# A change to a kernel

A Trainium2 kernel in Tile. Each change is traced through the code before it is run; then its result is given, and at the end why.

## The inputs

From the reference program:

~~~python
D_MODEL = 1024
BATCH = 1
SEQ = 2048
DEPTH = 1
GRID_W = 64
HEAD_DIM = 64
NA_HEADS = D_MODEL // 256
NA_WIDTH = NA_HEADS * HEAD_DIM
NA_KR_MAX = 8
NA_KC = 16
MLA_HEADS = D_MODEL // 128
MLA_NOPE = 64
MLA_ROPE = 32
MLA_V = 64
MLA_Q_RANK = 384
MLA_KV_RANK = 256
MLA_WIDTH = MLA_HEADS * MLA_V
ROPE_THETA = 10000.0
Q_BLOCK = 128
CONV_WIDTH = D_MODEL // 4
CONV_K = 3
D_MIX = NA_WIDTH + MLA_WIDTH + CONV_WIDTH
D_IN = 3 * NA_WIDTH + MLA_Q_RANK + MLA_KV_RANK + MLA_ROPE + 3 * CONV_WIDTH
OUT_GROUPS = D_MIX // HEAD_DIM
D_FF = -(-8 * D_MODEL // (3 * 256)) * 256
EPS = 1e-6
kernel_name = 'hybrid_na_mla_shortconv_encoder'
_drawn_inputs = setup_inputs
def setup_inputs(seed: int = 0) -> dict:
    key = jax.random.key(seed)
    ks = jax.random.split(key, 24)
    f32 = jnp.float32
    def dense(k, shape, fan_in, mult=1.0):
        return jax.random.normal(k, shape, f32) * (mult * fan_in ** -0.5)
    def gain(k, shape):
        return 1.0 + 0.05 * jax.random.normal(k, shape, f32)
    def small(k, shape, s):
        return s * jax.random.normal(k, shape, f32)
    L = DEPTH
    return {
        'x': jax.random.normal(ks[0], (BATCH, SEQ, D_MODEL), f32),
        'c': jax.random.normal(ks[1], (BATCH, D_MODEL), f32),
        'positions': jnp.broadcast_to(jnp.arange(SEQ, dtype=jnp.int32), (BATCH, SEQ)),
        'norm1_g': gain(ks[2], (L, D_MODEL)),
        'norm2_g': gain(ks[3], (L, D_MODEL)),
        'w_ada': dense(ks[4], (L, D_MODEL, 6 * D_MODEL), D_MODEL, 0.5),
        'b_ada': small(ks[5], (L, 6 * D_MODEL), 0.02),
        'w_in': dense(ks[6], (L, D_MODEL, D_IN), D_MODEL),
        'na_q_g': gain(ks[7], (L, HEAD_DIM)),
        'na_k_g': gain(ks[8], (L, HEAD_DIM)),
        'na_rpb': small(ks[9], (L, NA_HEADS, 2 * NA_KR_MAX - 1, 2 * NA_KC - 1), 0.05),
        'mla_q_a_g': gain(ks[10], (L, MLA_Q_RANK)),
        'mla_kv_a_g': gain(ks[11], (L, MLA_KV_RANK)),
        'mla_w_uq': dense(ks[12], (L, MLA_Q_RANK, MLA_HEADS * (MLA_NOPE + MLA_ROPE)), MLA_Q_RANK),
        'mla_w_ukv': dense(ks[13], (L, MLA_KV_RANK, MLA_HEADS * (MLA_NOPE + MLA_V)), MLA_KV_RANK),
        'mla_qn_g': gain(ks[14], (L, MLA_NOPE)),
        'mla_kn_g': gain(ks[15], (L, MLA_NOPE)),
        'mla_qr_g': gain(ks[16], (L, MLA_ROPE)),
        'mla_kr_g': gain(ks[17], (L, MLA_ROPE)),
        'conv_w': dense(ks[18], (L, CONV_K, CONV_WIDTH), CONV_K),
        'conv_b': small(ks[19], (L, CONV_WIDTH), 0.02),
        'out_norm_g': gain(ks[20], (L, D_MIX)),
        'w_out': dense(ks[21], (L, D_MIX, D_MODEL), D_MIX),
        'w_gu': dense(ks[22], (L, D_MODEL, 2 * D_FF), D_MODEL),
        'w_down': dense(ks[23], (L, D_FF, D_MODEL), D_FF),
    }
def setup_inputs(seed=0):
    import zlib
    import numpy as np
    out = dict(_drawn_inputs(seed))
    spreads = {}
    factors = {'norm1_g': 3.715,
     'norm2_g': 4.034,
     'na_q_g': 8.0,
     'na_k_g': 8.0,
     'na_rpb': 8.0,
     'mla_q_a_g': 8.0,
     'mla_kv_a_g': 5.076,
     'mla_qn_g': 8.0,
     'mla_kn_g': 8.0,
     'mla_qr_g': 8.0,
     'mla_kr_g': 8.0,
     'conv_b': 64.0,
     'out_norm_g': 4.079}
    for name, (base, spread) in spreads.items():
        noise = np.random.default_rng([zlib.crc32(name.encode()), seed]).standard_normal(out[name].shape)
        drawn = base * np.exp(spread * noise) if base else spread * noise
        out[name] = __import__('jax').numpy.asarray(drawn.astype(out[name].dtype))
    for name, factor in factors.items():
        out[name] = (out[name] * factor).astype(out[name].dtype)
    return out
~~~

## The kernel

This version passes the check below. Parts that the changes do not touch are left out, as marked.

~~~python
import math
from collections import deque
from contextlib import ExitStack
from functools import partial
import numpy as np
import concourse.bass as bass
import concourse.tile as tile
from concourse import mybir
from concourse.masks import make_identity
from concourse._compat import with_exitstack
F32 = mybir.dt.float32
F32R = mybir.dt.float32r
# ... lines 13 to 16 left out
AX = mybir.AxisListType
# ... lines 18 to 20 left out
P = 128
T = 2048
D = 1024
KD = D // P
CH = 512
NCH = T // CH
NTT = CH // P
HD = 64
NAH = 4
MH = 8
NOPE = 64
ROPE = 32
QKD = NOPE + ROPE
QR = 384
KVR = 256
FF = 2816
NFF = FF // P
EPS = 1e-6
GW = 64
# ... lines 40 to 55 left out
RWIN = [(0, 11), (4, 15), (12, 15), (20, 12)]
CWIN = [(0, 24), (8, 32), (24, 32), (40, 24)]
# ... lines 58 to 68 left out
def encoder_trunk(ctx: ExitStack, tc: tile.TileContext, x, cols, pos, inv, rg, ind, sel, b_ada, w_ada, w_adat, crow, w_in, w_conv3,
                  nbias, w_uq, w_ukv, w_out, w_gu, w_down, out, dbg=None):
    nc = tc.nc
    v, s, g, pe = nc.vector, nc.scalar, nc.gpsimd, nc.tensor
    dma = nc.sync.dma_start
    const = ctx.enter_context(tc.tile_pool(name="const", bufs=1))
    dram = ctx.enter_context(tc.tile_pool(name="dram", bufs=1, space=DRAM))
# ... lines 76 to 82 stand in the diff
    knh, knl = scratch([MH * NOPE, T], "knh"), scratch([MH * NOPE, T], "knl")
    krh, krl = scratch([ROPE + 1, T], "krh"), scratch([ROPE, T], "krl")
    vd = scratch([T, MH * HD], "vd")
    nqh, nql = scratch([NAH * HD, T], "nqh"), scratch([NAH * HD, T], "nql")
    nkhd, nkld = scratch([NAH * HD, T], "nkhd"), scratch([NAH * HD, T], "nkld")
    nvt = scratch([T, NAH * HD], "nvt")
    ident = const.tile([P, P], F32, name="ident")
    make_identity(nc, ident)
# ... lines 91 to 100 left out
    a2 = const.tile([P, KD], F32, name="a2")
    b2 = const.tile([P, KD], F32, name="b2")
    g1b = const.tile([P, D], F32, name="g1b")
    g2b = const.tile([P, D], F32, name="g2b")
# ... lines 105 to 108 left out
    def rstd(dst, ssq, n, inv_n):
        g.tensor_scalar(dst, ssq, inv_n, EPS, ALU.mult, ALU.add)
        g.tensor_tensor(out=dst, in0=dst, in1=mh[:, 0:1].broadcast_to([P, n]), op=ALU.pow)
    with ExitStack() as c1:
        mk = lambda name, bufs, **kw: c1.enter_context(tc.tile_pool(name=name, bufs=bufs, reuse_waits="tile", **kw))
# ... lines 114 to 119 left out
        small = mk("small", 4)
# ... lines 121 to 124 left out
        lat = mk("lat", 2)
        ev = mk("ev", 2)
# ... lines 127 to 131 left out
            return banks["tp"].tile([P, CH], F32, name="tp")
# ... lines 133 to 142 left out
        def ada_load(i, f, e):
            wt = ada.tile([P, D], F32, name="wt")
            r0 = (2 * i + e) * D + f * P
# ... lines 146 to 156 left out
        def ada_rows(dst, c0, j):
            js = slice(j * CH, (j + 1) * CH)
            st = {}
            def load(k0):
                if k0 == 0:
                    dma(dst[:, js], b_ada[:, c0 + j * CH:c0 + (j + 1) * CH].broadcast_to([P, CH]))
                    st["acc"] = adacc.tile([P, CH], F32, name="acc")
                acc = st["acc"]
                wt = ada.tile([P, 2, CH], F32, name="wt")
                dma(wt, w_ada[k0 * P:(k0 + 2) * P, c0 + j * CH:c0 + (j + 1) * CH].rearrange("(k p) n -> p k n", p=P))
                for k in range(2):
                    ck = cact[:, k0 + k:k0 + k + 1]
                    if k0 + k == 0:
                        v.tensor_scalar(acc, wt[:, k], ck, None, ALU.mult)
                    else:
                        v.scalar_tensor_tensor(acc, wt[:, k], ck, acc, ALU.mult, ALU.add)
            def put():
                ps = bank_tp()
                pe.matmul(ps, ones_f, st["acc"], start=True, stop=True)
                v.tensor_tensor(out=dst[:, js], in0=dst[:, js], in1=ps, op=ALU.add)
# ... lines 177 to 220 left out
        def split_w(raw, kk, n, eng=v):
# ... lines 222 to 229 left out
            raw = wr.tile([P, 2, CH], F32, name="raw")
# ... lines 231 to 234 left out
        stream, loaded, split, taken = [], [], [], [0]
# ... lines 236 to 238 left out
        def split_upto(n, eng=v):
# ... lines 240 to 249 left out
        side, slow, rare, ticks = deque(), deque(), deque(), [0]
# ... lines 251 to 278 left out
        def proj(hT, nk, n, before=None):
# ... lines 280 to 293 left out
        def split_scaled(tp, hi, lo, gcol, w=P):
# ... lines 295 to 299 left out
            xx = xp.tile([P, D], F32, name="xx")
# ... lines 301 to 310 left out
        def scale_x(xt, rx, c0=0, c1=D):
# ... lines 312 to 315 left out
        def modulate(tp, hT, f, eng, scalar=False):
            th = hp.tile([P, CH], F32R, name="hh")
            tl = hp.tile([P, CH], F32R, name="hl")
            s.activation(th, tp, AF.Identity, scale=a1[:, f:f + 1], bias=b1[:, f:f + 1])
            hf = junkp.tile([P, CH], F32, name="hf", bufs=2)
# ... lines 321 to 326 left out
        def p_cq(c, ps, then=None):
# ... lines 328 to 419 left out
                    tg = junkp.tile([P, CH], F32, name="hf", bufs=2)
# ... lines 421 to 455 left out
            gc = junkp.tile([P, CH], F32, name="hf", bufs=2)
            s.activation(gc, ps[2], AF.Copy)
            return gc
        def conv(c, j, ps, gc=None):
            tok0 = c * CH
            ut = cv.tile([P, CH + 4], F32, name="ut")
            gb = cv.tile([P, CH + 2], F32, name="gb")
# ... lines 463 to 566 left out
        for k0 in range(0, KD, 2):
# ... lines 568 to 586 left out
        with ExitStack() as c0:
            for name, n in (("tp", 1), ("mm", 7)):
                banks[name] = c0.enter_context(tc.tile_pool(name=name + "0", bufs=n, reuse_waits="tile", space=PSUM))
# ... lines 590 to 632 left out
        banks.update(tp=mk("ptp", 2, space=PSUM), mm=mk("pmm", 6, space=PSUM))
        rest = [lambda f=f, e=e: ada_cols(1, f, ada_load(1, f, e), e, a2, b2, C_N2)
                for f in range(KD) for e in range(2)]
        for d, c0 in ((g1b, 2 * D), (g2b, 5 * D)):
# ... lines 637 to 642 left out
        def drain():
            while side:
                tick()
        with tc.manual_schedule(engines={ET.PE, ET.SP}):
            for c in range(NCH):
# ... lines 648 to 654 left out
                drain()
# ... lines 656 to 664 left out
                drain()
# ... lines 666 to 669 left out
                drain()
# ... lines 671 to 673 left out
                drain()
# ... lines 675 to 693 left out
    mk4 = lambda name, bufs, **kw: c4.enter_context(tc.tile_pool(name=name, bufs=bufs, reuse_waits="tile", **kw))
    with ExitStack() as c3:
        mk3 = lambda name, bufs, **kw: c3.enter_context(tc.tile_pool(name=name, bufs=bufs, reuse_waits="tile", **kw))
# ... lines 697 to 703 left out
            kh = hd.tile([QKD + 1, T], F32R, name="kh")
# ... lines 705 to 722 left out
            ps = pmx.tile([P, 2, CH], F32, name="ps")
# ... lines 724 to 731 left out
        with ExitStack() as c2:
            mk = lambda name, bufs, **kw: c2.enter_context(tc.tile_pool(name=name, bufs=bufs, reuse_waits="tile", **kw))
# ... lines 734 to 751 left out
            def load_unit(r, cg):
# ... lines 753 to 759 left out
                rows = nvt.rearrange("(r q) d -> q r d", q=GW)[c0:c0 + wc]
# ... lines 761 to 771 left out
            def scores(r, cg, h):
                r0, nr = RWIN[r]
                c0, wc = CWIN[cg]
# ... lines 775 to 795 left out
                tp = pst.tile([P, CH], F32, name="tp")
# ... lines 797 to 820 left out
            units = [(r, cg, h) for r in range(4) for cg in range(4) for h in range(NAH)]
            prs, pts = {}, {}
            S1, S2 = 3, 5
            M0 = len(units) - 22
            NKA = (len(raws) - 18, len(raws) - 4)
            with tc.manual_schedule(engines={ET.SP}):
# ... lines 827 to 838 left out
                for i in range(len(units) + S2):
# ... lines 840 to 844 left out
                    if i < len(units):
                        r, cg, h = units[i]
# ... lines 847 to 853 left out
                        prs[i] = scores(*units[i])
                    if 0 <= i - S1 < len(units):
                        pts[i - S1] = flip(*units[i - S1], prs.pop(i - S1))
                    w = i - S2
                    if 0 <= w < len(units) and w % 2:
                        r, cg, h = units[w]
                        values(r, cg, h // 2, (pts.pop(w - 1), pts.pop(w)))
                hds.append(mk3("hdb", 1, side="right"))
                load_head(1)
        mk = mk3
        tTa = mk4("tTa", 1)
        small = mk4("small3", 4)
        t2 = mk4("t2", 6)
# ... lines 867 to 873 stand in the diff
        mo = mk("mo", 1)
        pmi = mk("pmi", 1, space=PSUM)
        pso = mk("pso", 1, space=PSUM)
        pst = mk("pst", 2, space=PSUM)
        def tmp(dt=F32):
            return t2.tile([P, CH], dt, name="t2")
        indf = sqp.tile([P, KD * 16], F32, name="indf")
        selr = sqp.tile([48, KD * P], F32R, name="selr")
        rhl = sqp.tile([48, CH], F32R, name="rhl")
        v.memset(rhl.bitcast(F32), 0.0)
        dma(indf, ind)
        for hf in range(2):
# ... lines 886 to 912 stand in the diff
            raws, sqs = {}, []
            order = (0, 1, 6, 7, 2, 3, 4, 5)
            def stats():
                for e in range(4):
                    f, sq = sqs.pop(0)
                    pe.matmul(st[e * 32:e * 32 + 16], indf[:, f * 16:(f + 1) * 16], sq, start=f in order[:4],
# ... lines 919 to 927 stand in the diff
                    g.tensor_tensor(out=sq, in0=raw, in1=raw, op=ALU.mult)
                else:
                    s.activation(sq, raw, AF.Square)
                sqs.append((f, sq))
                if i in (1, 3):
                    load(order[i + 3])
                if i % per == per - 1:
                    yield
                if i == 5:
                    stats()
            yield
            stats()
            yield
            v2 = tmp()
# ... lines 942 to 965 left out
        NP = T // P // 2
# ... lines 967 to 970 left out
        def put_max(u, m4):
            h, qc = u
            qh = heads[h][0]
            tp = pmi.tile([P, CH], F32, name="mi")
            pe.transpose(out=tp[:NTT, :P], in_=m4, identity=ident)
            mr = mxp.tile([NTT, P], F32R, name="mr")
            v.tensor_copy(mr, tp[:NTT, :P])
            dma(qh[QKD:QKD + 1, qc * CH:(qc + 1) * CH].bitcast(F32).rearrange("o (a b) -> o a b", a=NTT),
                mr.bitcast(F32))
        def pv(u, kp, tl):
            vt = heads[u[0]][4]
            for e in range(2):
                pe.matmul(tl["op"][e * HD:(e + 1) * HD], vt[:, 2 * kp + e], tl["p"][kp][:, e], start=kp == 0,
                          stop=kp == NP - 1, skip_group_check=True)
        def finish(u, tl):
            h, qc = u
# ... lines 987 to 994 stand in the diff
            if u == mla[-1] and stage < 3:
                pass
            elif u == mla[-1] and stage == 3:
                tl["sp"] = pmi.tile([P, CH], F32, name="mi")
                for e in range(2):
                    pe.matmul(tl["sp"][:1], ones_f[:, 0:1], acc[:, e], start=e == 0, stop=e == 1)
            elif stage == 0:
                g.tensor_tensor(out=acc[:, 0], in0=acc[:, 0], in1=acc[:, 1], op=ALU.add)
            elif stage == 1:
                tl["ah"] = mo.tile([P, CH], F32R, name="ah")
                s.activation(tl["ah"], acc[:, 0], AF.Copy)
            elif stage == 2:
                tl["al"] = mo.tile([P, CH], F32R, name="al")
                g.tensor_tensor(out=tl["al"], in0=acc[:, 0], in1=tl["ah"].bitcast(F32), op=ALU.subtract)
# ... lines 1009 to 1012 left out
            else:
                s2 = ms.tile([1, CH], F32, name="s2")
                s.activation(s2, tl["sp"][:1], AF.Square, scale=math.sqrt(EPS))
                dma(s2d[h:h + 1, qc * CH:(qc + 1) * CH], s2)
        def score(u, kp):
            h, qc = u
            qh, ql, kh, kl, _ = heads[h]
            qsl = slice(qc * CH, (qc + 1) * CH)
            st = pst.tile([P, 2, CH], F32, name="st")
            for e in range(2):
                ks = slice((2 * kp + e) * P, (2 * kp + e + 1) * P)
                pe.matmul(st[:, e], kh[:, ks], qh[:, qsl], start=True, stop=False)
                pe.matmul(st[:, e], kh[:QKD, ks], ql[:, qsl], start=False, stop=False)
                pe.matmul(st[:, e], kl[:, ks], qh[:QKD, qsl], start=False, stop=True)
            return st
        def weights(u, kp, st, tl):
            p = pw.tile([P, 2, CH], F32, name="p32")
            s.activation(p, st, AF.Exp, scale=SC)
            tl["p"][kp] = p
        def add_sums(kp, tl):
            acc, p = tl["acc"], tl["p"]
            if kp:
                a = p[0] if kp == 1 else acc
                g.tensor_tensor(out=acc[:, 0], in0=a[:, 0], in1=p[kp][:, 0], op=ALU.add)
                v.tensor_tensor(out=acc[:, 1], in0=a[:, 1], in1=p[kp][:, 1], op=ALU.add)
# ... lines 1038 to 1043 stand in the diff
            for n in range(0, nslots + 6, 2):
                ui, kp = n // NP, n % NP
                u = mla[ui] if n < nslots else None
                tail = ui >= len(mla) - 2
                prev = mla[ui - 1] if ui else None
                nxt = mla[ui + 2] if u and ui + 2 < len(mla) else None
                if u:
                    h, qc = u
                    if kp == 0:
                        state[u] = dict(p={}, op=None, acc=acp.tile([P, 2, CH], F32, name="acc"))
                        if nxt:
                            mxs[nxt] = new_max()
                    if kp == 4 and qc == 0 and 0 < h < MH - 1:
# ... lines 1057 to 1067 left out
                if n and n - 2 < nslots:
                    pu, pk = mla[(n - 2) // NP], (n - 2) % NP
                    ptl = state[pu]
# ... lines 1071 to 1076 left out
                if u:
                    if nxt:
                        max_step(*nxt, kp + 1, mxs[nxt])
                    add_sums(kp, tl)
                    weights(u, kp + 1, score(u, kp + 1), tl)
                    if kp == 0 and ui + 1 < len(mla) and mla[ui + 1] in mxs:
                        m4 = gather_max(mla[ui + 1])
# ... lines 1084 to 1089 stand in the diff
                            sums(prev, state[prev], stage)
                            if stage == 4:
                                del state[prev]
                if ui == len(mla) - 3 and kp == NP - 2:
                    mT = []
                    spare = pmx.tile([P, 2, CH], F32, name="ps")
                    nbank = iter(range(2 * KD))
                    side = mix_in(0, lambda n: tTa.tile([P, KD, CH], F32R, name=n), lambda: spare[:, next(nbank) % 2], mT, (v, g), 2, 1)
                    next(side)
# ... lines 1099 to 1109 stand in the diff
    xsp = mq("xs", 4)
    bankp = mk4("bank", 8, space=PSUM)
# ... lines 1112 to 1126 stand in the diff
        units.extend((len(stream) - 1, e) for e in range(n))
    def unit_split(raw, e):
        raw, kk = raw
        w = wsp.tile([P, 2, CH], F32R, name="whl")
# ... lines 1131 to 1145 stand in the diff
        r0, r1 = st["raw"]
        blocks = {"B11": r0[:, :, :P], "B12": r0[:, :, P:], "B21": r1[:, :, :P], "B22": r1[:, :, P:]}
        name = ORDER[e]
        def comb(out, a, b, op):
            t = t2.tile([P, KH, P], F32, name="t2")
            g.tensor_tensor(out=t, in0=a, in1=b, op=op)
            st[out] = t
        if name == "T2":
            comb("T1", blocks["B12"], blocks["B11"], ALU.subtract)
            comb("T2", blocks["B22"], st["T1"], ALU.subtract)
        elif name == "T3":
            comb("T3", blocks["B22"], blocks["B12"], ALU.subtract)
        elif name == "T4":
            comb("T4", blocks["B21"], st["T2"], ALU.subtract)
        src = blocks.get(name)
        if src is None:
            src = st[name]
        w = wsp.tile([P, 2, KH, P], F32R, name="whl")
# ... lines 1164 to 1187 stand in the diff
        i = taken[0]
        taken[0] += 1
        li = units[i][0]
        room = AHEAD
        j = li + 1
        while j < len(stream) and room >= stream[j][0]:
            room -= stream[j][0]
            j += 1
        while len(loaded) < min(j, len(stream)):
            loaded.append(stream[len(loaded)][1]())
        while len(done) < min(i + 4, len(units)):
            k, e = units[len(done)]
            if k >= len(loaded):
                break
            done.append(stream[k][2](loaded[k], e))
        return done[i]
    def step(side, n=1):
# ... lines 1205 to 1310 stand in the diff
        a = bank()
        prod(a, "A11", True)
        p1 = ev.tile([P, CH], F32, name="ev")
        s.activation(p1, a, AF.Copy)
        b = bank()
# ... lines 1316 to 1326 stand in the diff
        after(1, 1, u3)
# ... lines 1328 to 1337 stand in the diff
                gates[i, j] = ev.tile([P, CH], F32, name="ev")
            else:
                gates[i, j] = t
            s.activation(gates[i, j], t, AF.Silu)
        def up(i, j, t):
# ... lines 1343 to 1411 stand in the diff
def _bias_tables(rpb):
    rows = T // GW
    outs = []
    for rc in range(3):
        rgi = (0, 1, 3)[rc]
        for cc in range(3):
            cgi = (0, 1, 3)[cc]
            r0, nr = RWIN[rgi]
            c0, wc = CWIN[cgi]
            rq = np.arange(8)[:, None, None, None] + 8 * rgi
            cq = np.arange(16)[None, :, None, None] + 16 * cgi
            rk = np.arange(nr)[None, None, :, None] + r0
            ck = np.arange(wc)[None, None, None, :] + c0
# ... lines 1425 to 1432 left out
    return np.ascontiguousarray(np.concatenate(outs, axis=1))
# ... lines 1434 to 1439 left out
def _layout(i):
    z = {k: np.asarray(a) for k, a in i.items()}
    dup = lambda a: np.concatenate([a, a])
    rows = np.concatenate([
# ... lines 1444 to 1468 left out
def kernel(**inputs):
# ... lines 1470 to 1473 left out
    for name, a in _layout(inputs).items():
        a = np.ascontiguousarray(a)
        arrays[f"in_{name}"] = a
        args.append(nc.dram_tensor(f"in_{name}", a.shape, mybir.dt.from_np(a.dtype), kind="ExternalInput").ap())
# ... lines 1478 to 1482 left out
~~~

## The check

Each version is built for the chip and then run in the instruction-level simulator with its race detector on. The run must end, and the outputs must be finite and agree with the reference within bounds. A version can fail by a data race, a semaphore race, a deadlock, NaN or inf, wrong values, a read of memory that it has not written, or a refusal by the build. The simulator fills memory that was never written with NaN and refuses most reads of bytes that still belong to an earlier tile. Tile gives a tile its slot at its first write; tiles of one tag take their slots in the order in which the code first writes them, while other ready work may be reordered; a deadlock over slots is found when the kernel is built.

## Change 1, to the kernel above

~~~diff
--- before.py
+++ after.py
@@ -76,7 +76,7 @@
     def scratch(shape, name):
         return dram.tile(shape, F32, name=name)
     mixT = scratch([D, T], "mixT")
-    mixU = scratch([MH * HD, T], "mixU")
+    wdt = scratch([2 * FF, CH], "wdt")
     s2d = scratch([MH, T], "s2d")
     qnh, qnl = scratch([MH * NOPE, T], "qnh"), scratch([MH * NOPE, T], "qnl")
     qrh, qrl = scratch([MH * ROPE, T], "qrh"), scratch([MH * ROPE, T], "qrl")
@@ -867,7 +867,7 @@
         dwr = mk4("dwr", 4)
         c5 = ctx.enter_context(ExitStack())
         sqp = c5.enter_context(tc.tile_pool(name="sqp", bufs=1, reuse_waits="tile"))
-        xnp = c5.enter_context(tc.tile_pool(name="xnp", bufs=1, reuse_waits="tile"))
+        egp = c5.enter_context(tc.tile_pool(name="egp", bufs=2, reuse_waits="tile"))
         pw = mk("pw", 6)
         acp = mk("acp", 2)
         ms = mk("ms", 1)
@@ -886,27 +886,40 @@
             it = tmp()
             dma(it[:48], sel[:, hf * CH:(hf + 1) * CH])
             v.tensor_copy(selr[:, hf * CH:(hf + 1) * CH], it[:48])
-        def dw_load(w, gb, row0, n, half, k0):
-            hs = slice(half * CH, (half + 1) * CH)
+        def dw_load(w, row0, k0, n, c0):
             kk = min(2, n - k0)
             raw = dwr.tile([P, 2, CH], F32, name="draw")
-            dma(raw[:, :kk], w[row0 + k0 * P:row0 + (k0 + kk) * P, hs].rearrange("(k p) n -> p k n", p=P))
-            g.tensor_tensor(out=raw[:, :kk], in0=raw[:, :kk], in1=gb[:, None, hs].broadcast_to([P, kk, CH]),
-                            op=ALU.mult)
+            dma(raw[:, :kk], w[row0 + k0 * P:row0 + (k0 + kk) * P, c0:c0 + CH].rearrange("(k p) n -> p k n", p=P))
             return raw, kk
+        def wd_combos():
+            hr = FF // 2
+            wt = tTa.tile([P, KD, CH], F32, name="wt", tag="th")
+            blocks = lambda k: [wt[:, 4 * (k % 2) + e] for e in range(4)]
+            def load(k):
+                for e, t in enumerate(blocks(k)):
+                    r0 = (e // 2) * hr + k * P
+                    dma(t, w_down[r0:r0 + P, (e % 2) * CH:(e % 2 + 1) * CH])
+            load(0)
+            for k in range(NFF // 2):
+                yield
+                if k + 1 < NFF // 2:
+                    load(k + 1)
+                b11, b12, b21, b22 = blocks(k)
+                for i, (o, x0, x1) in enumerate(((b11, b12, b11), (b12, b22, b12), (b22, b22, b11), (b21, b21, b22))):
+                    yield
+                    g.tensor_tensor(out=o, in0=x0, in1=x1, op=ALU.subtract)
+                    r0 = (0, 2, 1, 3)[i] * hr + k * P
+                    dma(wdt[r0:r0 + P, :], o)
         def mix_in(c, pool, bank, res, adders, per, bper):
             csl = slice(c * CH, (c + 1) * CH)
             mh_, ml_ = pool("th"), pool("tl")
             e2 = sqp.tile([16, CH], F32, name="e2")
             g.memset(e2, EPS)
             dma(e2[4:12], s2d[:, csl])
-            lat = xnp.tile([P, NTT, CH], F32, name="xn")
             halves = lambda ap: ap.rearrange("(f p) n -> p f n", p=P)
             def load(f0):
                 f1 = f0 + 2
                 dma(mh_[:, f0:f1].bitcast(F32), halves(mixT[f0 * P:f1 * P, csl]))
-                if 2 <= f0 < 6:
-                    dma(lat[:, f0 - 2:f1 - 2], halves(mixU[(f0 - 2) * P:(f1 - 2) * P, csl]))
             load(0)
             load(6)
             st = bank()
@@ -919,9 +932,6 @@
                               stop=f in order[4:], skip_group_check=True)
             for i, f in enumerate(order):
                 raw = mh_[:, f].bitcast(F32)
-                if 2 <= f < 6:
-                    adders[f % 2].tensor_tensor(out=lat[:, f - 2], in0=raw, in1=lat[:, f - 2], op=ALU.add)
-                    raw = lat[:, f - 2]
                 raws[f] = raw
                 sq = tmp()
                 if c > 1:
@@ -987,8 +997,13 @@
             qsl = slice(qc * CH, (qc + 1) * CH)
             o = mo.tile([P, CH], F32, name="o", bufs=2)
             s.activation(o, tl["op"], AF.Copy)
-            dma(mixT[256 + h * HD:256 + (h + 1) * HD, qsl], o[:HD])
-            dma(mixU[h * HD:(h + 1) * HD, qsl], o[HD:])
+            tl["o"] = o, mo.tile([HD, CH], F32, name="o2")
+            dma(tl["o"][1], o[HD:])
+        def join(u, tl):
+            h, qc = u
+            o, o2 = tl["o"]
+            g.tensor_tensor(out=o2, in0=o2, in1=o[:HD], op=ALU.add)
+            dma(mixT[256 + h * HD:256 + (h + 1) * HD, qc * CH:(qc + 1) * CH], o2)
         def sums(u, tl, stage):
             h, qc = u
             acc = tl["acc"]
@@ -1038,6 +1053,7 @@
         for u in mla[:2]:
             put_max(u, gather_max(u))
         state = {}
+        combos = wd_combos()
         m4 = None
         nslots = len(mla) * NP
         with tc.manual_schedule(engines={ET.PE, ET.Activation, ET.DVE, ET.Pool}):
@@ -1084,6 +1100,10 @@
                     if kp == 2 and m4 is not None:
                         put_max(mla[ui + 1], m4)
                         m4 = None
+                if n >= 16 and n % 4 == 0:
+                    next(combos, None)
+                if prev and kp == 2:
+                    join(prev, state[prev])
                 if prev:
                     for stage, at in enumerate((0, 2, 2, 4, 4)):
                         if kp == at:
@@ -1099,11 +1119,12 @@
                 if tail and u:
                     next(side, None)
                 if ui == len(mla) - 1 and kp == 2 and u:
-                    pre = [dw_load(w_out, g1b, 0, KD, 0, k0) for k0 in (0, 2)]
+                    pre = [dw_load(w_out, 0, k0, KD, 0) for k0 in (0, 2)]
             for _ in side:
                 pass
     PAIRS = NCH // 2
     KH = KD // 2
+    NK = NFF // 2
     mq = lambda name, bufs, **kw: c4.enter_context(tc.tile_pool(name=name, bufs=bufs, reuse_waits="tile", side="right", **kw))
     blk = mq("blk", 1)
     wsp = mq("wsp", 6)
@@ -1112,15 +1133,9 @@
     bank = lambda: bankp.tile([P, CH], F32, name="bk")
     x1d = scratch([T, D], "x1d")
     h2d = scratch([D, T], "h2d")
-    actd = scratch([FF, T], "actd")
-    def split2(src, n=2):
-        out = []
-        for e in range(n):
-            w = wsp.tile([P, 2, CH], F32R, name="whl")
-            s.activation(w[:, 0], src[:, e], AF.Copy)
-            v.tensor_tensor(out=w[:, 1], in0=src[:, e], in1=w[:, 0].bitcast(F32), op=ALU.subtract)
-            out.append(w)
-        return out
+    actd = scratch([PAIRS * 7 * NK * P, CH], "actd")
+    ss2 = small.tile([P, 2 * NTT, 2], F32, name="ss2", bufs=1)
+    rs2 = small.tile([P, 2 * NTT], F32, name="rs2", bufs=1)
     stream, loaded, units, done = [], list(pre), [], []
     def item(raws, load, prep, n):
         stream.append((raws, load, prep))
@@ -1131,15 +1146,16 @@
         s.activation(w[:, 0], raw[:, e], AF.Copy)
         v.tensor_tensor(out=w[:, 1], in0=raw[:, e], in1=w[:, 0].bitcast(F32), op=ALU.subtract)
         return w
-    def rows_of(w, gb, row0, n, half):
-        for k0 in range(0, n, 2):
-            item(1, partial(dw_load, w, gb, row0, n, half, k0), unit_split, min(2, n - k0))
     ORDER = ("B11", "T2", "B21", "T3", "T1", "T4", "B22")
+    LEFT = ("A11", "S2", "A12", "S3", "S1", "A22", "S4")
     def gate_load(f, u):
         raws = []
         for kh in range(2):
             raw = dwr.tile([P, KH, 2 * P], F32, name="draw")
-            dma(raw, w_gu[kh * KH * P:(kh + 1) * KH * P, u * FF + f * P:u * FF + (f + 2) * P].rearrange("(k p) n -> p k n", p=P))
+            for j in range(2):
+                c0 = u * FF + (j * NK + f) * P
+                dma(raw[:, :, j * P:(j + 1) * P],
+                    w_gu[kh * KH * P:(kh + 1) * KH * P, c0:c0 + P].rearrange("(k p) n -> p k n", p=P))
             raws.append(raw)
         return {"raw": raws}
     def gate_prep(st, e):
@@ -1164,24 +1180,26 @@
         s.activation(w[:, 0], src, AF.Copy)
         v.tensor_tensor(out=w[:, 1], in0=src, in1=w[:, 0].bitcast(F32), op=ALU.subtract)
         return w
-    def act_load(ff, c):
-        raw = dwr.tile([P, 2, CH], F32, name="draw")
-        dma(raw, actd[ff * P:(ff + 2) * P, c * CH:(c + 1) * CH].rearrange("(k p) n -> p k n", p=P))
-        return raw, 2
+    def down_rows(name):
+        if name[0] == "B":
+            return w_down, (int(name[1]) - 1) * NK * P, (int(name[2]) - 1) * CH
+        return wdt, (int(name[1]) - 1) * NK * P, 0
+    act_row = lambda p, op: (p * 7 + LEFT.index(op)) * NK * P
     for c in range(NCH):
         for half in range(2):
-            rows_of(w_out, g1b, 0, KD, half)
+            for k0 in range(0, KD, 2):
+                item(1, partial(dw_load, w_out, 0, k0, KD, half * CH), unit_split, 2)
     for p in range(PAIRS):
-        for f in range(0, NFF, 2):
+        for f in range(NK):
             for u in range(2):
                 item(2, partial(gate_load, f, u), gate_prep, 7)
-        for c in (2 * p, 2 * p + 1):
-            for half in range(2):
-                for ff in range(0, NFF, 2):
-                    item(1, partial(dw_load, w_down, g2b, ff * P, 2, half, 0), unit_split, 0)
-                    item(1, partial(act_load, ff, c), unit_split, 0)
-                    i = len(stream)
-                    units.extend((i - 2 + k, e) for e in range(2) for k in range(2))
+        for op, name in zip(LEFT, ORDER):
+            w, r0, c0 = down_rows(name)
+            for k0 in range(0, NK, 2):
+                item(1, partial(dw_load, actd, act_row(p, op), k0, NK, 0), unit_split, 0)
+                item(1, partial(dw_load, w, r0, k0, NK, c0), unit_split, 0)
+                i = len(stream)
+                units.extend((i - 2 + k, e) for e in range(min(2, NK - k0)) for k in range(2))
     taken = [0]
     AHEAD = 3
     def unit_next():
@@ -1205,106 +1223,165 @@
         for _ in range(n):
             for gen in side:
                 next(gen, None)
+    def drain(side):
+        for gen in side:
+            for _ in gen:
+                pass
     def three(ps, th, tl, wh, wl, first, last):
         pe.matmul(ps, th, wh, start=first, stop=False, skip_group_check=True)
         pe.matmul(ps, th, wl, start=False, stop=False, skip_group_check=True)
         pe.matmul(ps, tl, wh, start=False, stop=last, skip_group_check=True)
-    def out_proj(c, lhs, side):
+    pending = []
+    def stores():
+        while pending:
+            dma(*pending.pop(0))
+    def tokens(c, t):
+        return slice(c * CH + t * P, c * CH + (t + 1) * P)
+    def out_proj(c, lhs, side, x1=None):
         for half in range(2):
             hs = slice(half * CH, (half + 1) * CH)
             ps = [bank() for _ in range(NTT)]
             xs = []
             for k in range(KD):
                 w = unit_next()
-                if k == 2:
+                if k == 1:
                     for t in range(NTT):
-                        xx = xsp.tile([P, CH], F32, name="xs")
-                        dma(xx, x[c * CH + t * P:c * CH + (t + 1) * P, hs])
+                        xx = xsp.tile([P, CH], F32, name="xs") if x1 is None else x1[:, t, hs]
+                        dma(xx, x[tokens(c, t), hs])
                         xs.append(xx)
                 th, tl = lhs[k]
                 for t in range(NTT):
                     sl = slice(t * P, (t + 1) * P)
                     three(ps[t], th[:, sl], tl[:, sl], w[:, 0], w[:, 1], k == 0, k == KD - 1)
+                if k == 4:
+                    stores()
                 step(side)
             for t in range(NTT):
-                v.tensor_tensor(out=xs[t], in0=xs[t], in1=ps[t], op=ALU.add)
-            for t in range(NTT):
-                dma(x1d[c * CH + t * P:c * CH + (t + 1) * P, hs], xs[t])
-        for gen in side:
-            for _ in gen:
-                pass
-    def norm2(c, name):
-        yield
-        yield
-        x1 = blk.tile([P, NTT, D], F32, name=name)
-        for t in range(NTT):
-            dma(x1[:, t], x1d[c * CH + t * P:c * CH + (t + 1) * P, :])
+                eg = egp.tile([P, CH], F32, name="eg")
+                v.tensor_tensor(out=eg, in0=ps[t], in1=g1b[:, hs], op=ALU.mult)
+                g.tensor_tensor(out=xs[t], in0=xs[t], in1=eg, op=ALU.add)
+                if x1 is None:
+                    s.activation(eg, xs[t], AF.Square, accum_out=ss2[:, (c - 2) * NTT + t, half:half + 1])
+                pending.append((x1d[tokens(c, t), hs], xs[t]))
+        drain(side)
+    def norm2(x1, h):
         yield
         ss = small.tile([P, NTT, 2], F32, name="ss3")
-        for hf in range(2):
-            for t in range(NTT):
+        for t in range(NTT):
+            for hf in range(2):
                 s.activation(tmp(), x1[:, t, hf * CH:(hf + 1) * CH], AF.Square, accum_out=ss[:, t, hf:hf + 1])
+            if t % 2:
+                yield
         s1 = small.tile([P, NTT], F32, name="s13")
         v.reduce_sum(s1, ss, axis=AX.X)
         rs = small.tile([P, NTT], F32, name="rs3")
         rstd(rs, s1, NTT, 1.0 / D)
+        yield
         for t in range(NTT):
             v.tensor_scalar(x1[:, t], x1[:, t], rs[:, t:t + 1], None, ALU.mult)
         yield
         yield
-        yield
-        hs = []
         for f in range(KD):
             yield
             tp = bank()
             for t in range(NTT):
                 pe.transpose(out=tp[:, t * P:(t + 1) * P], in_=x1[:, t, f * P:(f + 1) * P], identity=ident)
-            h = tmp()
-            s.activation(h, tp, AF.Identity, scale=a2[:, f:f + 1], bias=b2[:, f:f + 1])
-            hs.append(h)
-            if f % 2:
-                for e in range(2):
-                    dma(h2d[(f - 1 + e) * P:(f + e) * P, c * CH:(c + 1) * CH], hs[f - 1 + e])
-    PLACE = {"A11": "th", "S2": "tl", "A12": "q0", "S3": "q1", "S1": "q2", "A22": "m0", "S4": "m1"}
-    spare = [t2]
-    def block_load(p, i, j, k):
-        a = spare[0].tile([P, CH], F32, name="t2" if spare[0] is t2 else "ev")
-        f, c = j * KH + k, 2 * p + i
-        dma(a, h2d[f * P:(f + 1) * P, c * CH:(c + 1) * CH])
-        return a
+            s.activation(h[:, f], tp, AF.Identity, scale=a2[:, f:f + 1], bias=b2[:, f:f + 1])
+    def norm2_later():
+        s1 = small.tile([P, 2 * NTT], F32, name="s12", bufs=1)
+        v.reduce_sum(s1, ss2, axis=AX.X)
+        rstd(rs2, s1, 2 * NTT, 1.0 / D)
+        for i in range(2 * NTT):
+            for half in range(2):
+                xa = n2.tile([P, CH], F32, name="n2")
+                dma(xa, x1d[tokens(2, i), half * CH:(half + 1) * CH])
+                yield
+                v.tensor_scalar(xa, xa, rs2[:, i:i + 1], None, ALU.mult)
+                yield
+                tp = bank()
+                for j in range(KH):
+                    pe.transpose(out=tp[:, j * P:(j + 1) * P], in_=xa[:, j * P:(j + 1) * P], identity=ident)
+                h = n2.tile([P, KH, P], F32, name="n2")
+                for j in range(KH):
+                    f = half * KH + j
+                    s.activation(h[:, j], tp[:, j * P:(j + 1) * P], AF.Identity, scale=a2[:, f:f + 1], bias=b2[:, f:f + 1])
+                pending.append((h2d[half * CH:(half + 1) * CH, tokens(2, i)].rearrange("(j p) n -> p j n", p=P), h))
+                yield
+    PLACE = {"A11": "th", "S2": "tl", "A12": "q1", "S3": "m0", "S1": "m1", "A22": "q0", "S4": "q2"}
+    def block(name):
+        pool = tTa if name in ("th", "tl") else blk
+        return pool.tile([P, KD, CH], F32, name=name)
+    def hi_lo(S, op):
+        if op not in S:
+            S[op] = block(PLACE[op])
+        return S[op].bitcast(F32R).rearrange("p (e k) n -> p e k n", e=2)
     def put(S, op, k, src):
-        if op not in S:
-            pool = tTa if PLACE[op] in ("th", "tl") else blk
-            S[op] = pool.tile([P, 2, KH, CH], F32R, name=PLACE[op])
-        s.activation(S[op][:, 0, k], src, AF.Copy)
-        v.tensor_tensor(out=S[op][:, 1, k], in0=src, in1=S[op][:, 0, k].bitcast(F32), op=ALU.subtract)
-    def operands_early(p, S):
+        d = hi_lo(S, op)
+        s.activation(d[:, 0, k], src, AF.Copy)
+        v.tensor_tensor(out=d[:, 1, k], in0=src, in1=d[:, 0, k].bitcast(F32), op=ALU.subtract)
+    def first_early(S, h0, h1):
         for k in range(KH):
-            a11, a12 = block_load(p, 0, 0, k), block_load(p, 0, 1, k)
-            a21, a22 = block_load(p, 1, 0, k), block_load(p, 1, 1, k)
+            put(S, "A11", k, h0[:, k])
+            put(S, "A12", k, h0[:, KH + k])
+            yield
+            t = tmp()
+            g.tensor_tensor(out=t, in0=h1[:, k], in1=h1[:, KH + k], op=ALU.add)
+            g.tensor_tensor(out=t, in0=t, in1=h0[:, k], op=ALU.subtract)
+            put(S, "S2", k, t)
+            yield
+    def first_late(S, h0, h1):
+        for k in range(KH):
+            t = tmp()
+            g.tensor_tensor(out=t, in0=h0[:, k], in1=h1[:, k], op=ALU.subtract)
+            put(S, "S3", k, t)
+        for k in range(KH):
+            t = tmp()
+            g.tensor_tensor(out=t, in0=h1[:, k], in1=h1[:, KH + k], op=ALU.add)
+            put(S, "S1", k, t)
+        S["A22"], S["S4"] = h1, h0
+        for k in range(KH):
+            put(S, "A22", k, h1[:, KH + k])
+        s2 = hi_lo(S, "S2").bitcast(F32)
+        for k in range(KH):
+            for e in range(2):
+                g.tensor_tensor(out=h0[:, KH + k], in0=h0[:, KH + k], in1=s2[:, e, k], op=ALU.subtract)
+            put(S, "S4", k, h0[:, KH + k])
+    def operands(p, S):
+        for k in range(KH):
+            a = []
+            for i in range(2):
+                for j in range(2):
+                    t = tmp()
+                    f, c = j * KH + k, 2 * p + i
+                    dma(t, h2d[f * P:(f + 1) * P, c * CH:(c + 1) * CH])
+                    a.append(t)
+            a11, a12, a21, a22 = a
+            for _ in range(4):
+                yield
             put(S, "A11", k, a11)
             put(S, "A12", k, a12)
+            yield
+            put(S, "A22", k, a22)
             g.tensor_tensor(out=a22, in0=a21, in1=a22, op=ALU.add)
+            yield
             put(S, "S1", k, a22)
-            s2 = spare[0].tile([P, CH], F32, name="t2" if p == 0 else "ev")
-            g.tensor_tensor(out=s2, in0=a22, in1=a11, op=ALU.subtract)
-            put(S, "S2", k, s2)
             g.tensor_tensor(out=a21, in0=a11, in1=a21, op=ALU.subtract)
+            yield
             put(S, "S3", k, a21)
+            g.tensor_tensor(out=a22, in0=a22, in1=a11, op=ALU.subtract)
             yield
-    def operands_late(p, S):
-        for k in range(KH):
-            a22, a12 = block_load(p, 1, 1, k), block_load(p, 0, 1, k)
-            put(S, "A22", k, a22)
-            for e in range(2):
-                g.tensor_tensor(out=a12, in0=a12, in1=S["S2"][:, e, k].bitcast(F32), op=ALU.subtract)
+            put(S, "S2", k, a22)
+            g.tensor_tensor(out=a12, in0=a12, in1=a22, op=ALU.subtract)
+            yield
             put(S, "S4", k, a12)
-    def gate_set(S, after):
+            for _ in range(4):
+                yield
+    def gate_set(S, after, side):
         def prod(ps, op, first):
             w = unit_next()
+            d = hi_lo(S, op)
             for k in range(KH):
-                ks = slice(k * P, (k + 1) * P)
-                th, tl = S[op][:, 0, k], S[op][:, 1, k]
+                th, tl = d[:, 0, k], d[:, 1, k]
                 pe.matmul(ps, w[:, 0, k], th, start=first and k == 0, stop=False, skip_group_check=True)
                 pe.matmul(ps, w[:, 0, k], tl, start=False, stop=False, skip_group_check=True)
                 pe.matmul(ps, w[:, 1, k], th, start=False, stop=k == KH - 1, skip_group_check=True)
@@ -1316,11 +1393,13 @@
         prod(b, "S2", True)
         u2 = ev.tile([P, CH], F32, name="ev")
         v.tensor_tensor(out=u2, in0=p1, in1=b, op=ALU.add)
+        step(side)
         prod(a, "A12", False)
         after(0, 0, a)
         prod(b, "S3", False)
         u3 = ev.tile([P, CH], F32, name="ev")
         v.tensor_tensor(out=u3, in0=p1, in1=b, op=ALU.add)
+        step(side)
         c = bank()
         prod(c, "S1", True)
         v.tensor_tensor(out=u3, in0=u3, in1=c, op=ALU.add)
@@ -1328,10 +1407,11 @@
         prod(b, "A22", False)
         v.tensor_tensor(out=p1, in0=p1, in1=b, op=ALU.add)
         after(1, 0, p1)
+        step(side)
         prod(c, "S4", False)
         v.tensor_tensor(out=u2, in0=u2, in1=c, op=ALU.add)
         after(0, 1, u2)
-    def gate_up(p, f, S):
+    def gate_up(p, f, S, side):
         gates, outs = {}, {}
         def gate(i, j, t):
             if (i, j) == (0, 0):
@@ -1343,69 +1423,111 @@
             sg = gates[i, j]
             (v if (i, j) == (0, 0) else g).tensor_tensor(out=sg, in0=sg, in1=t, op=ALU.mult)
             outs[i, j] = sg
-        gate_set(S, gate)
+        gate_set(S, gate, side)
         stores()
-        gate_set(S, up)
-        for (i, j), t in outs.items():
-            rows, csl = slice((f + j) * P, (f + j + 1) * P), slice((2 * p + i) * CH, (2 * p + i + 1) * CH)
-            pending.append((actd[rows, csl], t))
-    pending = []
-    def stores():
-        while pending:
-            dma(*pending.pop(0))
-    def down(c, half, side, n_side=1):
-        hs = slice(half * CH, (half + 1) * CH)
-        ps = [bank() for _ in range(NTT)]
+        gate_set(S, up, side)
+        a11, a12, a21, a22 = outs[0, 0], outs[0, 1], outs[1, 0], outs[1, 1]
+        def out(op, t):
+            r0 = act_row(p, op) + f * P
+            pending.append((actd[r0:r0 + P, :], t))
+        def comb(op, x0, x1, kind, eng):
+            t = xsp.tile([P, CH], F32, name="xs")
+            eng.tensor_tensor(out=t, in0=x0, in1=x1, op=kind)
+            out(op, t)
+            return t
+        out("A11", a11)
+        out("A22", a22)
+        comb("S3", a11, a21, ALU.subtract, v)
+        t = comb("S1", a21, a22, ALU.add, g)
+        t = comb("S2", t, a11, ALU.subtract, v)
+        out("A12", a12)
+        comb("S4", a12, t, ALU.subtract, v)
+    def down(p, side):
+        pool = {n: [dnp.tile([P, CH], F32, name=f"{n}{t}") for t in range(NTT)] for n in ("p1", "u2", "u3")}
+        p1, u2, u3 = pool["p1"], pool["u2"], pool["u3"]
+        four = lambda: [bank() for _ in range(NTT)]
         xs = []
-        for f0 in range(0, NFF, 2):
-            for e in range(2):
-                w, a = unit_next(), unit_next()
+        def prod(ps, first, at=None):
+            for k in range(NK):
+                a, w = unit_next(), unit_next()
                 for t in range(NTT):
                     sl = slice(t * P, (t + 1) * P)
-                    three(ps[t], a[:, 0, sl], a[:, 1, sl], w[:, 0], w[:, 1], f0 + e == 0, f0 + e == NFF - 1)
-                step(side, n_side)
-            if f0 == 0:
-                stores()
-            if f0 == NFF - 6:
-                for t in range(NTT):
-                    xx = ev.tile([P, CH], F32, name="ev")
-                    dma(xx, x1d[c * CH + t * P:c * CH + (t + 1) * P, hs])
-                    xs.append(xx)
+                    three(ps[t], a[:, 0, sl], a[:, 1, sl], w[:, 0], w[:, 1], first and k == 0, k == NK - 1)
+                if k == 4:
+                    stores()
+                if k == 7 and at:
+                    i, j = at
+                    for t in range(NTT):
+                        xx = xsp.tile([P, CH], F32, name="xs")
+                        dma(xx, x1d[tokens(2 * p + i, t), j * CH:(j + 1) * CH])
+                        xs.append(xx)
+                step(side)
+        def add(dst, x0, ps):
+            for t in range(NTT):
+                v.tensor_tensor(out=dst[t], in0=x0[t], in1=ps[t], op=ALU.add)
+        def put_out(i, j, src):
+            gb = g2b[:, j * CH:(j + 1) * CH]
+            for t in range(NTT):
+                e = u3[t] if src is a else src[t]
+                v.tensor_tensor(out=e, in0=src[t], in1=gb, op=ALU.mult)
+                xx = xs.pop(0)
+                g.tensor_tensor(out=xx, in0=xx, in1=e, op=ALU.add)
+                pending.append((out[tokens(2 * p + i, t), j * CH:(j + 1) * CH], xx))
+        a = four()
+        prod(a, True)
         for t in range(NTT):
-            v.tensor_tensor(out=xs[t], in0=xs[t], in1=ps[t], op=ALU.add)
-            pending.append((out[c * CH + t * P:c * CH + (t + 1) * P, hs], xs[t]))
+            s.activation(p1[t], a[t], AF.Copy)
+        b = four()
+        prod(b, True)
+        add(u2, p1, b)
+        prod(a, False, (0, 0))
+        put_out(0, 0, a)
+        prod(b, False)
+        add(u3, p1, b)
+        c = four()
+        prod(c, True, (1, 1))
+        add(u3, u3, c)
+        put_out(1, 1, u3)
+        prod(b, False, (1, 0))
+        add(p1, p1, b)
+        put_out(1, 0, p1)
+        prod(c, False, (0, 1))
+        add(u2, u2, c)
+        put_out(0, 1, u2)
+        drain(side)
     with tc.manual_schedule(engines={ET.PE, ET.SP}):
         mTs = {0: mT}
         def mix(c):
             mTs[c] = []
-            alloc = lambda n: (tTa if c % 2 == 0 else blk).tile([P, KD, CH], F32R, name=(n if c % 2 == 0 else "m" + "hl".index(n[1]).__str__()))
+            alloc = lambda n: (tTa if c % 2 == 0 else blk).tile([P, KD, CH], F32R, name=n if c % 2 == 0 else f"m{'hl'.index(n[1])}")
             return mix_in(c, alloc, bank, mTs[c], (v, g), 2, 2)
         S = {}
-        out_proj(0, mTs[0], [mix(1)])
-        out_proj(1, mTs[1], [mix(2), norm2(0, "q0")])
-        out_proj(2, mTs[2], [mix(3), norm2(1, "q1")])
-        out_proj(3, mTs[3], [operands_early(0, S)])
+        x1a = block("q0").rearrange("p (t h) n -> p t (h n)", h=2)
+        out_proj(0, mTs[0], [mix(1)], x1a)
+        x1b = block("q1").rearrange("p (t h) n -> p t (h n)", h=2)
+        h0 = block("q2")
+        out_proj(1, mTs[1], [norm2(x1a, h0), mix(2)], x1b)
+        h1 = block("q0")
+        out_proj(2, mTs[2], [norm2(x1b, h1), mix(3)])
+        out_proj(3, mTs[3], [first_early(S, h0, h1)])
+        first_late(S, h0, h1)
         c5.close()
-        ev = mk4("ev", 12)
-        spare[0] = ev
         for p in range(PAIRS):
-            operands_late(p, S)
-            for f in range(0, NFF, 2):
-                gate_up(p, f, S)
-            last = p == PAIRS - 1
-            if not last:
+            with ExitStack() as cg:
+                ev = cg.enter_context(tc.tile_pool(name=f"ev{p}", bufs=10, reuse_waits="tile"))
+                side = []
+                if p == 0:
+                    n2 = cg.enter_context(tc.tile_pool(name="n2", bufs=2, reuse_waits="tile"))
+                    side = [norm2_later()]
+                for f in range(NK):
+                    gate_up(p, f, S, side)
+                drain(side)
+            with ExitStack() as cd:
+                dnp = cd.enter_context(tc.tile_pool(name=f"dn{p}", bufs=1, reuse_waits="tile"))
+                last = p == PAIRS - 1
                 S = {}
-                side = [norm2(2 * p + 2, "m0"), norm2(2 * p + 3, "m1")]
-                down(2 * p, 0, side[:1])
-                down(2 * p, 1, side[1:])
-                side = [operands_early(p + 1, S)]
-                down(2 * p + 1, 0, side)
-                down(2 * p + 1, 1, [])
-            else:
-                for c in (2 * p, 2 * p + 1):
-                    for half in range(2):
-                        down(c, half, [])
-        stores()
+                down(p, [] if last else [operands(p + 1, S)])
+                stores()
     if dbg:
         for name, ap in dbg.items():
             dma(ap, {"mixT": mixT, "s2d": s2d}[name])
~~~

### Trace

1. Hunks in order.
 - DRAM scratch `mixU` goes, `wdt` [5632, 512] arrives.
 - Pool `xnp` (one 8 KiB tile) becomes `egp` (two 2 KiB tiles).
 - `dw_load` loses its gain multiply. `wd_combos` is new and uses `tTa` tag "th". `mix_in` loses the `mixU` sum.
 - `finish` keeps `o` and adds `o2`; `join` is new and writes `mixT`.
 - The attention loop calls `combos` and `join`.
 - `actd` becomes [2·7·11·128, 512]; `ss2` and `rs2` are new; `split2`, `rows_of` and `act_load` go.
 - `gate_load` pairs columns f and f+11. The down stream becomes seven products of 11 units.
 - `out_proj` loads `xs` at k == 1, multiplies by `g1b`, and defers its stores to `pending`.
 - `norm2`, `norm2_later`, `first_early`, `first_late` and `operands` replace the earlier operand code.
 - `gate_set`/`gate_up` take `side` and make combinations in `xs`. `down` uses `dnp`. The driver is rewritten.

2. `wd_combos`: does `wt` leave tag "th" before `mix_in(0)` takes it? The generator has 11·5 = 55 yields, so 56 calls finish it. Calls come at n = 16, 20, …; the 56th is at n = 16 + 55·4 = 236. The side for chunk 0 starts at ui = 29, kp = 6, so n = 238, with 32 units of NP = 8. It is finished in time.
 Values: b11 becomes B12−B11 = T1 (row block 0); b12 becomes B22−B12 = T3 (block 2); b22 becomes B22−T1 = T2 (block 1); b21 becomes B21−T2 = T4 (block 3). `down_rows` takes `int(name[1]) - 1`, the same blocks. The in-place order reads b12 before overwriting it, and b22 likewise. Closed.

3. `join`: `o[HD:]` reaches partitions 0–63 through a DMA into `o2`, then `o2 + o[:HD]` runs on GpSimd with both inputs in SBUF starting at partition 0. That is legal for the engine, which lacks PSUM. For the last unit, n = 258 gives ui = 32, kp = 2, prev = `mla[31]`, so its join is issued, and `del state[prev]` comes only at stage 4 (kp = 4). The exact place of the `finish` call is left out.

4. `norm2` scales `x1a` in place while its store is deferred. Is the store still written before the scaling? Half 0 of chunk 0 is flushed at half 1, k == 4. Half 1 is flushed in `out_proj(1)`, half 0, k == 4, where `stores()` stands before `step(side)`. The generator's steps at k = 0..3 reach its opening yield, the squares in two parts, then the statistics; scaling falls at the k = 4 step, after the store in code order. The tracked write-after-read keeps it right.

5. `out_proj` with `x1 is None`, chunks 2 and 3. The lines are `xx = xsp.tile([P, CH], F32, name="xs")` and `dma(xx, x[tokens(c, t), hs])` at k == 1; `stores()` at k == 4; and after the k loop `pending.append((x1d[tokens(c, t), hs], xs[t]))`. The pool is `xsp = mq("xs", 4)`, and one half takes four tiles.
 By hand, c = 2, half 0: at k = 1 four tiles take the four slots. At k = 4, `stores()` sends chunk 1's half 1 from `x1b`. At the end four stores from xs tiles 0–3 enter `pending`.
 c = 2, half 1: at k = 0 nothing is stored. At k = 1 tiles 4–7 need slots, their first write being the DMA from `x`. All four slots belong to tiles 0–3. Their last accessors are the four stores in `pending`, which reach the code only at k = 4.

6. Does anything flush `pending` between the end of half 0 and k = 1 of half 1? `stores()` is called in `out_proj` at k == 4, in `gate_up`, in `down`, and at the end of each pair. `step(side)` runs `norm2(x1b, h1)` and `mix(3)`; neither calls it, and `mix_in`'s printed lines hold only loads. So no.

7. Could the scheduler move the stores ahead of the loads? Both are `dma = nc.sync.dma_start`, issued on SP, and the driver opens `tc.manual_schedule(engines={ET.PE, ET.SP})`, which keeps SP in written order. The load of tile 4 therefore precedes the stores of tiles 0–3 on SP. The load waits for a slot; the slot waits for a store; the store is behind the load. The Trainium skill (DMA page) says a DMA's semaphore wait happens on the issuing sequencer before dispatch, so the later store cannot pass. This is a cycle with no outside party, independent of timing. Freeing after the `g.tensor_tensor` is not possible either, as the store reads the same tile.
 The removed code stored `xs` at the end of each half, before the next half's loads, so the cycle is new. Chunks 0 and 1 escape because they pass `x1a` and `x1b`.

8. The same test on the other deferred stores. `gate_up`: four xs tiles per f are made after the second set, and the preceding f's are flushed between the sets; order is right. `ev`: seven tiles per f over ten slots; the fourth tile of the next f may want a slot whose store comes later on SP, but that store waits only on finished data and on loads of the already-next item, so no ring. `n2`: h of iteration 2 need not wait for the store of h1, since its own `xa` has been read by the transposes by then and its slot is free; SP's intervening loads do not need h2. `down`: stores at k == 4, new xs at k == 7; right order.

9. Space: `egp` 4 KiB replaces 8 KiB; `ev0` 20 KiB plus `n2` 4 KiB equals the former 24 KiB; `dn` is 12·2 = 24 KiB. No growth of note. `norm2_later` reads x1d of chunk 3 from iteration 8 on (f ≥ 4), after the flush in f = 0.

10. Ranking: the SP ring in `out_proj(2)`, half 1, is certain on every schedule and is found when slots are assigned, before any simulated value. No earlier refusal was found. The forecast is a deadlock over the four "xs" slots.

Verdict before the run: it deadlocks (chance of passing: 5 in 100).

### Result

The version deadlocked.

~~~text
DeadlockException: Deadlock detected!
Tile xs_14942 (needed by I-14943, InstDMACopy from kernel.py::1250) is waiting for a slot of tag 'xs' (without tag= or offset=, a tile's tag is its name) of pool 'xs' (bufs=4); all of that tag's slots are held by xs_14709, xs_14711, xs_14713, xs_14715.
Tile eg_15154 (needed by I-15155, InstTensorTensor from kernel.py::1261) is waiting for a slot of tag 'eg' (without tag= or offset=, a tile's tag is its name) of pool 'egp' (bufs=2); all of that tag's slots are held by eg_15146, eg_15150.
If the tiles on a line above must be live at the same time, raise bufs= for their tag or give some of them another tag.
  line 1601, in kernel: with tile.TileContext(nc, schedule_with_timeline_sim=True) as tc:
~~~

## Trying a fix

Steps 5 to 7 found this fault. The load for xs_14942 needs a slot, while xs_14709, 14711, 14713 and 14715 hold all four "xs" slots until `stores()` at k == 4. The waiting eg_15154 follows from it. The deferred stores must precede the k == 1 loads on SP.

~~~diff
--- before.py
+++ after.py
@@ -1246,4 +1246,5 @@
                 w = unit_next()
                 if k == 1:
+                    stores()
                     for t in range(NTT):
                         xx = xsp.tile([P, CH], F32, name="xs") if x1 is None else x1[:, t, hs]
@@ -1254,6 +1255,4 @@
                     sl = slice(t * P, (t + 1) * P)
                     three(ps[t], th[:, sl], tl[:, sl], w[:, 0], w[:, 1], k == 0, k == KD - 1)
-                if k == 4:
-                    stores()
                 step(side)
             for t in range(NTT):
~~~

The four stores now stand before the next four loads on SP and wait only for sums of the finished half, whose loads were issued earlier, so the ring opens with no added space. The `x1a` and `x1b` stores move earlier and stay ahead of the scaling. A hidden second fault remains possible: the last `ev` tiles are stored after their pool closes, inside `down`. The build traced that far, so a pass is likelier than not. Chance of passing: 77 in 100.

The patched version was refused by the build.

~~~text
DOES NOT COMPILE: [INTERNAL_ERROR] [NCC_INLA001] Unhandled exception with message: === BIR verification failed ===
Reason: Instruction output is consumed by FP32r matmult I-15703 but is not rounded to FP32r
Instruction: I-14889
Opcode: Activation
Instruction Source: (Activation: I-14889)Source Kernel "kernel:"File "kernel.py",line 1288
Output index: 0
Argument AP:
Access Pattern: [[4096,128],[1,512]]
Offset: 0
Memory Location: {q0_14671}@SB<0,147424>(128x16384)#Internal DebugInfo: <q0_14671||[128, 8, 512]>
[cut]
~~~

### A second try, on top of the first

The first fault is gone: slots are assigned, and a refusal that the deadlock hid now shows. Activation I-14889 writes offset 0 of q0_14671, unrounded, and FP32r matmult I-15703 consumes that location. The tile is `h1 = block("q0")`: `norm2` fills `h[:, f]` in F32, then `first_late` sets `S["A22"], S["S4"] = h1, h0`, and `prod` reads the same tile as F32R. The rounded overwrite by `put` evidently does not clear the older writer for the verifier. The rest of the message is cut. `h0` in "q2", read as S4, has the same slip. Rounding in `norm2` would lose the low part, so A22 and S4 need fresh tiles of tags "q0" and "q2", with their sources moved into `tmp()` tiles first.

~~~diff
--- before.py
+++ after.py
@@ -1338,12 +1338,20 @@
             g.tensor_tensor(out=t, in0=h1[:, k], in1=h1[:, KH + k], op=ALU.add)
             put(S, "S1", k, t)
-        S["A22"], S["S4"] = h1, h0
+        a22 = []
         for k in range(KH):
-            put(S, "A22", k, h1[:, KH + k])
+            t = tmp()
+            v.tensor_copy(t, h1[:, KH + k])
+            a22.append(t)
+        for k in range(KH):
+            put(S, "A22", k, a22[k])
         s2 = hi_lo(S, "S2").bitcast(F32)
+        s4 = []
         for k in range(KH):
-            for e in range(2):
-                g.tensor_tensor(out=h0[:, KH + k], in0=h0[:, KH + k], in1=s2[:, e, k], op=ALU.subtract)
-            put(S, "S4", k, h0[:, KH + k])
+            t = tmp()
+            g.tensor_tensor(out=t, in0=h0[:, KH + k], in1=s2[:, 0, k], op=ALU.subtract)
+            g.tensor_tensor(out=t, in0=t, in1=s2[:, 1, k], op=ALU.subtract)
+            s4.append(t)
+        for k in range(KH):
+            put(S, "S4", k, s4[k])
     def operands(p, S):
         for k in range(KH):
~~~

`hi_lo` now makes new tiles that only rounded writes reach, while `h1` and `h0` stay F32 throughout. Each new tile waits for the last read of the old one, and every source is moved out before the first `put`. At most four moved sources must live at once, which with T1 and T2 of `gate_prep` fills the six "t2" slots, and no space is added. The values are the same. The stores of `ev` tiles after their pool closes remain the main risk, with unseen numeric or race faults behind it. Chance of passing: 77 in 100.

The patched version passed the check.

The run confirms that the slots are assigned and the verifier accepts the operand tiles; the patched version was not run on a chip. The first edit cures the ring of stores. The second edit meets the verifier's rule by writing A22 and S4 to fresh tiles; by the code, the operand values are the same as before it. It gives up the in-place reuse of `h1` and `h0`, with four more copies. The S4 hunk was never tested alone.

## Why change 1 failed

Two rules decide the case. A flush on a queue held in written order must precede loads that need the slots it frees; this comes from the code's SP order and the slot accounting. Before the change, each half stored its `xs` tiles at its end, ahead of the next half's loads.

The second comes from the build's verifier: where an FP32r matmult reads a location, an Activation named as its writer must round its output, and a later rounded overwrite in the same tile did not satisfy it. By the code, `put` does overwrite those bytes of `h1` before `prod` reads them, so the objection is to the shared tile and not to a value. Before the change, `put` allocated its operands as separate F32R tiles, apart from the F32 data they were made from.

On a chip. The build stops while the instructions are being ordered, so no program exists and nothing reaches a chip.

The trace in hindsight. Steps 5 to 7 decided the deadlock, and the result confirms their ring. The `eg` line was not foreseen, but adds no second cause.

The trace missed the second fault. Step 10's "No earlier refusal was found" holds, yet no step asked whether a tile filled in F32 may later be read as F32R, which `S["A22"], S["S4"] = h1, h0` made happen.

Step 8 has a false detail: "the fourth tile of the next f may want a slot whose store comes later on SP". Of the seven `ev` tiles per f, three (a11, a22, a12) go to `out`; the others need no store, so seven of the ten slots can serve that tile and the ones before it.

Step 1's "seven products of 11 units" miscounts: a product has 11 steps of k, and each takes two entries of `units`, so 22. Neither bears on the faults. The last `ev` stores, issued in `down` after their pool closes, were a risk named in the tries; the patched version passed with them.

To carry over. When stores are deferred to a later flush on a queue held in written order, check that the flush comes before the next loads into the same pool whenever the pool cannot hold the tiles not yet flushed together with those of the next loads, and check every call variant, here `x1` given and `x1 is None`. When a tile filled in F32 is reused in place as the operand of an FP32r matmult, check its earlier writers too: the build can refuse an unrounded one even where it is overwritten.
